# A change to a kernel

A Trainium2 kernel in Tile. Each change is traced through the code before it is run; then its result is given, and at the end why.

## The inputs

From the reference program:

~~~python
D_MODEL = 1024
BATCH = 1
SEQ = 2048
DEPTH = 1
N_META = 16
SSM_WIDTH = D_MODEL // 2
SSM_GROUP = 16
SSM_GROUPS = SSM_WIDTH // SSM_GROUP
SSM_STATE = 64
MLSTM_WIDTH = D_MODEL // 2
MLSTM_HEADS = 4
MLSTM_HEAD_DIM = MLSTM_WIDTH // MLSTM_HEADS
MLSTM_CHUNK = 64
QK_CONV = 4
FFN_DIM = 2816
FFN_CONV = 3
NORM_EPS = 1e-6
PAD_LOG_INPUT_GATE = -1e4
IN_WIDTHS = (SSM_WIDTH, MLSTM_WIDTH, MLSTM_WIDTH, MLSTM_WIDTH, MLSTM_WIDTH, MLSTM_HEADS, MLSTM_HEADS, D_MODEL, D_MODEL)
IN_SPLITS = tuple(int(s) for s in np.cumsum(IN_WIDTHS)[:-1])
N_IN = int(sum(IN_WIDTHS))
kernel_name = 'hybrid_s5_mlstm_gated_trunk'
~~~

The reference program's inputs, by name, type and shape:

~~~text
x: float32 [1, 2048, 1024]
meta_tokens: float32 [16, 1024]
g_mix_pre: float32 [1, 1024]
g_mix_post: float32 [1, 1024]
w_in: float32 [1, 1024, 4616]
b_gates: float32 [1, 8]
ssm_lambda_re: float32 [1, 32, 64]
ssm_lambda_im: float32 [1, 32, 64]
ssm_b_re: float32 [1, 32, 64, 16]
ssm_b_im: float32 [1, 32, 64, 16]
ssm_c_re: float32 [1, 32, 16, 64]
ssm_c_im: float32 [1, 32, 16, 64]
ssm_d: float32 [1, 32, 16]
ssm_log_dt: float32 [1, 32]
w_ssm_glu: float32 [1, 512, 512]
w_qk_conv: float32 [1, 4, 1024]
b_qk_conv: float32 [1, 1024]
g_head_norm: float32 [1, 512]
w_branch_ssm: float32 [1, 512, 1024]
w_branch_mlstm: float32 [1, 512, 1024]
w_out: float32 [1, 1024, 1024]
g_ffn_pre: float32 [1, 1024]
g_ffn_post: float32 [1, 1024]
w_ffn_gate: float32 [1, 1024, 2816]
w_ffn_up: float32 [1, 1024, 2816]
w_ffn_conv: float32 [1, 3, 2816]
b_ffn_conv: float32 [1, 2816]
w_ffn_down: float32 [1, 2816, 1024]
~~~

## The kernel

This version passes the check below. Parts that the changes do not touch are left out, as marked.

~~~python
import math
from contextlib import ExitStack
import concourse.bass as bass
import concourse.tile as tile
from concourse import mybir
from concourse._compat import with_exitstack
from concourse.masks import make_identity
F32 = mybir.dt.float32
F32R = mybir.dt.float32r
I32 = mybir.dt.int32
AF = mybir.ActivationFunctionType
ALU = mybir.AluOpType
PSUM = bass.MemoryType.PSUM
DRAM = bass.MemoryType.DRAM
L = 2064
NM = 16
D = 1024
KD = 8
FF = 2816
NF = 22
EPS = 1e-6
MAGIC = 12582912.0
NEG = -1e30
C8 = 258
PS_BUFS = {"mm": 2, "ac": 4, "tp": 2}
OB = 10
QK_GAIN = 4.0 * math.sqrt(128.0)
class Small:
    def __init__(self, pl, prefix, bufs):
        self.pl, self.prefix, self.bufs = pl, prefix, bufs
    def tile(self, shape, dt, tag, name):
        return self.pl.tile(shape, dt, tag=self.prefix + tag, name=name, bufs=self.bufs)
def tok_tiles():
    yield 0, 0, NM
    for i in range(16):
        yield i + 1, NM + 128 * i, 128
# ... lines 37 to 46 left out
):
    nc = tc.nc
    S, V, G, P, T = nc.scalar, nc.vector, nc.gpsimd, nc.sync, nc.tensor
    def pool(stack, name, bufs=1, side=None, space=None):
        kw = {}
        if side:
            kw["side"] = side
        if space is not None:
            kw["space"] = space
        return stack.enter_context(tc.tile_pool(name=name, bufs=bufs, reuse_waits="tile", **kw))
    dp = pool(ctx, "scratch", space=DRAM)
    u_d = dp.tile([32, 8, 16, C8], F32, name="u_d")
    rs_d = dp.tile([17, 128], F32, name="rs_d")
    v_d = dp.tile([L, 512], F32, name="v_d")
    qk_d = dp.tile([8, 128, L], F32, name="qk_d")
    o_d = dp.tile([4, 128, L], F32, name="o_d")
    gab_d = dp.tile([16, 128, L], F32, name="gab_d")
    yb_d = dp.tile([L, 512], F32, name="yb_d")
    ys_d = dp.tile([32, 16, 8, C8], F32, name="ys_d")
    nmx_d = dp.tile([68, 128], F32, name="nmx_d")
    h1_d = dp.tile([L, D], F32, name="h1_d")
    h2_d = dp.tile([128, KD, L], F32, name="h2_d")
    o3_d = dp.tile([512, D], F32, name="o3_d")
    t13_d = dp.tile([128, 4, 1024], F32, name="t13_d")
    t42_d = dp.tile([128, 4, 1024], F32, name="t42_d")
    y_d = dp.tile([NF, 128, 2048], F32, name="y_d")
    s_d = dp.tile([8, 4, 128, 11, 128], F32, name="s_d")
    wt_d = dp.tile([2, 4, 128, 11, 256], F32, name="wt_d")
    yo_d = dp.tile([16, 128, 512], F32, name="yo_d")
    win_d = dp.tile([8, 128, 512], F32, name="win_d")
    tt_d = dp.tile([8, 128, 512], F32, name="tt_d")
    wo1_d = dp.tile([8, 128, 512], F32, name="wo1_d")
    e_d = dp.tile([8, 128, 4 * 66], F32, name="e_d")
    const = pool(ctx, "const")
    ident = const.tile([128, 128], F32, name="ident")
    make_identity(nc, ident)
    neghalf = const.tile([128, 8], F32, name="neghalf")
    V.memset(neghalf, -0.5)
    S.activation(neghalf[:, 1:2], neghalf[:, 0:1], AF.Copy)
    def bcast_row(dst, src_row):
        P.dma_start(out=dst, in_=src_row.partition_broadcast(dst.shape[0]))
    def rstd_of(pl, ssq, rows, n, scale):
        ms = pl.tile([128, n], F32, tag="ms", name="ms")
        V.tensor_scalar(ms[:rows], ssq[:rows], scale, EPS, ALU.mult, ALU.add)
        rs = pl.tile([128, n], F32, tag="rs", name="rs")
        G.tensor_tensor(rs[:rows], ms[:rows], neghalf[:rows, :n], ALU.pow)
        return rs
    g3 = const.tile([128, KD], F32, name="g3")
    halo = const.tile([128, NF, 2], F32, name="halo")
    cwf = const.tile([128, NF, 3], F32, name="cwf")
    cbf = const.tile([128, NF], F32, name="cbf")
    def ffn_constants():
        P.dma_start(out=g3, in_=g_ffn_pre)
        P.dma_start(out=cwf, in_=conv_f)
        P.dma_start(out=cbf, in_=b_f)
    def norm_rows(t, pl, t0, rows, post=None):
# ... lines 103 to 105 left out
        else:
            P.dma_start(out=xt, in_=x[t0 - NM:t0 - NM + 128, :])
            P.dma_start(out=hs, in_=o3_d[t0 - NM - 1536:t0 - NM - 1408, :])
            sq = pl.tile([128, 1], F32, tag="sqo", name="sqo")
# ... lines 110 to 114 left out
        ssq = pl.tile([128, 1], F32, tag="ssq", name="ssq")
# ... lines 116 to 118 left out
    def norm_cols(t, t0, rows):
        xt, hs = t[:, 0:D], t[:, D:2 * D]
        hr = xt.rearrange("p (k t) -> p k t", k=KD)
        per = 4 if rows > 64 else 8
        for q in range(8 // per):
            tp = pst("tp", [128, per, rows])
            for j in range(per):
                k = q * per + j
                T.transpose(tp[:, j, :], hs[:rows, k * 128:(k + 1) * 128], ident[:rows, :rows])
            ks = slice(q * per, q * per + per)
            V.tensor_tensor(hr[:, ks, :rows], tp, g3[:, ks].unsqueeze(2).to_broadcast([128, per, rows]), ALU.mult)
        P.dma_start(out=h2_d[:, :, t0:t0 + rows], in_=hr[:, :, :rows])
    def split_w(pl, ws, n, scale=1.0):
        wh = pl.tile([128, n], F32R, tag="wh", name="wh")
        wl = pl.tile([128, n], F32R, tag="wl", name="wl")
        S.activation(wh, ws, AF.Copy, scale=scale)
        if scale == 1.0:
            V.tensor_tensor(wl, ws, wh.bitcast(F32), ALU.subtract)
        else:
            V.scalar_tensor_tensor(wl, ws, scale, wh.bitcast(F32), ALU.mult, ALU.subtract)
        return wh, wl
    def load_w(pl, src, n, scale=1.0):
        ws = pl.tile([128, n], F32, tag="ws", name="ws")
        P.dma_start(out=ws, in_=src)
        wh, wl = split_w(pl, ws, n, scale)
        kt = n // 128
        r = "p (k f) -> p k f"
        return wh.rearrange(r, k=kt), wl.rearrange(r, k=kt)
    def mm3(ps, lh, ll, rh, rl, first, last):
        T.matmul(out=ps, lhsT=lh, rhs=rh, start=first, stop=False)
        T.matmul(out=ps, lhsT=lh, rhs=rl, start=False, stop=False)
        T.matmul(out=ps, lhsT=ll, rhs=rh, start=False, stop=last)
    def mm3x(ps, lh, ll, rh, rl, first, last):
        T.matmul(out=ps, lhsT=lh, rhs=rh, start=first, stop=False, skip_group_check=True)
        T.matmul(out=ps, lhsT=lh, rhs=rl, start=False, stop=False, skip_group_check=True)
        T.matmul(out=ps, lhsT=ll, rhs=rh, start=False, stop=last, skip_group_check=True)
    TN = [(0, 414), (414, 414), (828, 412), (1240, 412), (1652, 412)]
# ... lines 156 to 158 left out
    def pst(tag, shape):
        return psp.tile(shape, F32, tag=tag, name=tag, bufs=PS_BUFS[tag])
# ... lines 161 to 164 left out
    hTh = hp.tile([128, KD, L], F32R, name="hTh")
    hTl = hp.tile([128, KD, L], F32R, name="hTl")
    G_t = gp.tile([128, 17, 8], F32, name="G_t")
    V.memset(G_t, 0.0)
    RS = gp.tile([128, 17], F32, name="RS")
    V.memset(RS, 1.0)
    rb = gp.tile([128, L], F32, name="rb")
    tiles = list(tok_tiles())
    with ExitStack() as phV:
# ... lines 174 to 176 left out
        g1 = ap_.tile([128, KD], F32, name="g1", bufs=1)
        P.dma_start(out=g1, in_=g_mix_pre)
        vh1 = [dw.tile([128, D], F32R, tag="wh", name="vh1") for _ in range(2)]
        vl1 = [dw.tile([128, D], F32R, tag="wl", name="vl1") for _ in range(2)]
        vh0 = uw.tile([128, KD, 264], F32R, name="vh0")
        vl0 = uw.tile([128, KD, 264], F32R, name="vl0")
        wg = uw.tile([128, KD, 8], F32, name="wg")
        def split(hi, lo, w):
            S.activation(hi, w, AF.Copy)
            V.tensor_tensor(lo, w, hi.bitcast(F32), ALU.subtract)
        def v_weights(k):
            pl_, tag = (dw, "ws") if k < 4 else (ap_, "xt")
            ws = pl_.tile([128, D], F32, tag=tag, name="uws").rearrange("p (k n) -> p k n", k=2)
            P.dma_start(out=ws, in_=w_v[k * 128:(k + 2) * 128, :].rearrange("(k p) n -> p k n", k=2))
            split(vh0[:, k:k + 2, 8:264], vl0[:, k:k + 2, 8:264], ws[:, :, 0:256])
            v1 = lambda t: t[k // 4].rearrange("p (k n) -> p k n", k=4)[:, k % 4:k % 4 + 2]
            split(v1(vh1), v1(vl1), ws[:, :, 256:512])
        def h_piece(c0, n, k0, nk):
            xs = ap_.tile([128, 576], F32, tag="xs", name="xs", bufs=3)[:, :nk * n].rearrange("p (k c) -> p k c", k=nk)
            P.dma_start(out=xs, in_=h0_t[k0 * 128:(k0 + nk) * 128, c0:c0 + n].rearrange("(k p) c -> p k c", k=nk))
            for i in range(nk):
                k = k0 + i
                dh, dl = hTh[:, k, c0:c0 + n], hTl[:, k, c0:c0 + n]
                S.activation(dh, xs[:, i], AF.Copy, scale=g1[:, k:k + 1])
                V.scalar_tensor_tensor(dl, xs[:, i], g1[:, k:k + 1], dh.bitcast(F32), ALU.mult, ALU.subtract)
        def token_scale(i, t0, rows):
            xt = ap_.tile([128, D], F32, tag="xt", name="xt")
            P.dma_start(out=xt[:rows], in_=meta[0:NM, :] if i == 0 else x[t0 - NM:t0 - NM + 128, :])
            ssq = ap_.tile([128, 1], F32, tag="ssq", name="ssq")
            S.activation(xt[:rows], xt[:rows], AF.Square, accum_out=ssq[:rows])
            ms = ap_.tile([128, 1], F32, tag="ms", name="ms")
            V.tensor_scalar(ms[:rows], ssq[:rows], 1.0 / D, EPS, ALU.mult, ALU.add)
            G.tensor_tensor(RS[:rows, i:i + 1], ms[:rows], neghalf[:rows, 0:1], ALU.pow)
        def v_tile(i, t0, rows):
            R = slice(0, rows)
# ... lines 212 to 217 left out
            ev = uw.tile([128, 520], F32, tag="uev", name="uev", bufs=2)
# ... lines 219 to 225 left out
        P.dma_start(out=wg, in_=w_g.rearrange("(k p) n -> p k n", k=KD))
# ... lines 227 to 245 left out
        rsr = uw.tile([17, 128], F32, name="rsr", bufs=1)
        V.tensor_copy(rsr, tpr)
        P.dma_start(out=rs_d, in_=rsr)
        bcast_row(rb[:, 0:NM], rs_d[0:1, 0:NM])
        P.dma_start(out=rb[:, NM:L], in_=rs_d[1:17, :].rearrange("a t -> (a t)").partition_broadcast(128))
    def v_round(pl, dst, src):
        V.tensor_scalar(dst, src, MAGIC, None, ALU.add)
        V.tensor_scalar(dst, dst, MAGIC, None, ALU.subtract)
    def v_exp(pl, xin, n, pre):
        def t(nm, dt=F32):
            return pl.tile([128, n], dt, tag=pre + nm, name=pre + nm)
# ... lines 257 to 271 left out
        for src in (n1, nn):
# ... lines 273 to 277 left out
    def v_sincos(pl, th, n, pre):
        def t(nm):
            return pl.tile([128, n], F32, tag=pre + nm, name=pre + nm)
# ... lines 281 to 304 left out
    def dense_tiles(m, pieces=TN, tags=("mm",)):
        wh, wl = load_w(dw, w_m[m], D)
        for i, (n0, n) in enumerate(pieces):
            ps = pst(tags[i % len(tags)], [128, n])
            for k in range(KD):
                mm3(ps, wh[:, k], wl[:, k], hTh[:, k, n0:n0 + n], hTl[:, k, n0:n0 + n], k == 0, k == KD - 1)
            yield n0, n, ps
    TG = [(NM - 2 + 410 * i, 410) for i in range(5)]
    def dense_gate(m, pl, dst):
        for n0, n, ps in dense_tiles(m, TG):
            ev = pl.tile([128, 414], F32, tag="ev", name="ev")
            V.tensor_tensor(ev[:, :n], ps, rb[:, n0:n0 + n], ALU.mult)
            S.activation(ev[:, :n], ev[:, :n], AF.Tanh, scale=0.5)
            P.dma_start(out=dst[:, n0:n0 + n], in_=ev[:, :n])
    def dense_u(m, pl):
        for n0, n, ps in dense_tiles(28 + m, [(344 * i, 344) for i in range(6)], ("ac", "mm")):
            if n0 % 1032 == 0:
                ut = pl.tile([128, 8, 129], F32, tag="ut", name="ut")
            c0 = (n0 % 1032) // 8
            V.tensor_tensor(ut[:, :, c0:c0 + 43], ps.rearrange("p (c j) -> p j c", j=8),
                            rb[:, n0:n0 + n].rearrange("p (c j) -> p j c", j=8), ALU.mult)
            if n0 % 1032 == 688:
                h0 = n0 // 1032 * 129
                for g in range(8):
                    P.dma_start(out=u_d[m * 8 + g, :, :, h0:h0 + 129].rearrange("j h c -> h j c"),
                                in_=ut[g * 16:(g + 1) * 16])
    def ssm(pl):
        def load_blk(blk):
            wi = pl.tile([128, 4, 128], F32, tag="wi", name="wi")
            tt = pl.tile([128, 4, 128], F32, tag="tt", name="tt")
            w1 = pl.tile([128, 4, 128], F32, tag="w1", name="w1")
            et = pl.tile([128, 4, 66], F32, tag="et", name="et", bufs=2)
            for dst, src in ((wi, win_d), (tt, tt_d), (w1, wo1_d)):
                P.dma_start(out=dst.rearrange("p g c -> p (g c)"), in_=src[blk])
            P.dma_start(out=et.rearrange("p g a -> p (g a)"), in_=e_d[blk])
            ug = pl.tile([128, 4, C8], F32, tag="ug", name="ug", bufs=2)
            P.dma_start(out=ug, in_=u_d[blk * 4:blk * 4 + 4].rearrange("g j h c -> (j h) g c"))
            return wi, tt, w1, et, ug
        nxt = load_blk(0)
        for blk in range(8):
            wi, tt, w1, et, ug = nxt
            for g in range(4):
                cc = pl.tile([128, 17, 16], F32, tag="cc", name="cc", bufs=2)
                ss = pl.tile([128, 17, 16], F32, tag="ss", name="ss", bufs=2)
                tb = pl.tile([128, 17, 16], F32, tag="tb", name="tb")
# ... lines 350 to 362 left out
                vs = pl.tile([128, C8], F32, tag="vs", name="vs")
                S.activation(vs[0:64], vp[64:128], AF.Copy)
                S.activation(vs[64:128], vp[0:64], AF.Copy)
                a1 = pl.tile([128, C8], F32, tag="a1", name="a1", bufs=2)
# ... lines 367 to 369 left out
                xr = pl.tile([128, C8], F32, tag="xr", name="xr")
                V.tensor_tensor_scan(xr, R8[:, blk * 4 + g:blk * 4 + g + 1].to_broadcast([128, C8]), a1, 0.0,
                                     ALU.mult, ALU.add)
                xc = pl.tile([128, C8], F32, tag="xc", name="xc", bufs=2)
                xs = pl.tile([128, C8], F32, tag="xs", name="xs", bufs=2)
# ... lines 375 to 383 left out
                yo = pl.tile([128, C8], F32, tag="yo", name="yo", bufs=3)
# ... lines 385 to 388 left out
    def dense_qk(m, pl, wt, bt):
        prev = None
        for n0, n, ps in dense_tiles(m):
            buf = pl.tile([128, 3 + 414], F32, tag="buf", name="buf", bufs=3)
# ... lines 393 to 398 left out
            c = pl.tile([128, 414], F32, tag="c", name="c", bufs=2)
# ... lines 400 to 402 left out
            t = pl.tile([128, 414], F32, tag="t", name="t", bufs=2)
# ... lines 404 to 406 left out
    def mlstm(pl):
        ghb = pl.tile([128, 512], F32, tag="ghb", name="ghb", bufs=1)
# ... lines 409 to 411 left out
        for c, t0, rows in tok_tiles():
            qt = pl.tile([128, 4, 128], F32, tag="qt", name="qt")
            kt = pl.tile([128, 4, 128], F32, tag="kt", name="kt")
            vt = pl.tile([128, 4, 129], F32, tag="vt", name="vt")
            nm = pl.tile([128, 4, 128], F32, tag="nm", name="nm")
            R = slice(0, rows)
# ... lines 418 to 427 left out
            arg = pl.tile([128, 4, 128], F32, tag="arg", name="arg")
# ... lines 429 to 435 left out
            kw = pl.tile([128, 4, 128], F32, tag="kw", name="kw")
            V.tensor_tensor(kw[R], tp, colv(W_t)[R].unsqueeze(2).to_broadcast([rows, 4, 128]), ALU.mult)
            if cst is not None:
                qs = pl.tile([128, 4, 128], F32, tag="qs", name="qs")
# ... lines 440 to 442 left out
            ssq = pl.tile([128, 4], F32, tag="ssq", name="ssq")
            dn = pl.tile([128, 4], F32, tag="dn", name="dn")
            junk = pl.tile([128, 128], F32, tag="junk", name="junk")
# ... lines 446 to 460 left out
            ms = pl.tile([128, 4], F32, tag="ms", name="ms")
# ... lines 462 to 464 left out
            rs = pl.tile([128, 4], F32, tag="rs", name="rs")
            G.tensor_tensor(rs[R], ms[R], neghalf[R, 0:4], ALU.pow)
            V.tensor_tensor(rs[R], rs[R], dn[R], ALU.mult)
            yb = pl.tile([128, 512], F32, tag="yb", name="yb")
# ... lines 469 to 472 left out
            if c < 16:
                cn = pl.tile([128, 4, 129], F32, tag="cst", name="cst")
# ... lines 475 to 491 left out
    A_t = gp.tile([128, 68], F32, name="A_t")
    W_t = gp.tile([128, 68], F32, name="W_t")
    EM_t = gp.tile([128, 68], F32, name="EM_t")
    DM_t = gp.tile([128, 2, 68], F32, name="DM_t")
    mask = gp.tile([128, 128], F32, name="mask")
# ... lines 497 to 499 left out
    with ExitStack() as phG:
        gw = pool(phG, "gwork", side="right")
        bg = gw.tile([128, 8], F32, name="bg")
        bcast_row(bg, b_gates)
        gb_ = gw.tile([128, 8, 17], F32, name="gb_")
# ... lines 505 to 507 left out
        naf = gw.tile([128, 68], F32, name="naf")
        V.scalar_tensor_tensor(naf, f, -1.0, f, ALU.mult, ALU.min)
        e = v_exp(gw, naf, 68, "ge")
        s = gw.tile([128, 68], F32, name="s")
# ... lines 512 to 514 left out
        s2 = gw.tile([128, 68], F32, name="s2")
        V.tensor_tensor(s2, s, s, ALU.mult)
        q = gw.tile([128, 68], F32, name="q")
# ... lines 518 to 521 left out
        lf = gw.tile([128, 4, 17], F32, name="lf")
        li = gw.tile([128, 4, 17], F32, name="li")
# ... lines 524 to 527 left out
        for r0, c0, c1 in ((128, 1, 17), (NM, 0, 1)):
# ... lines 529 to 534 left out
        lr = gw.tile([68, 2, 128], F32, name="lr")
        V.tensor_copy(lr, tpr)
        zr = gw.tile([68, 128], F32, name="zr")
        V.memset(zr, 0.0)
        b = gw.tile([68, 128], F32, name="b")
        V.tensor_tensor_scan(b, lr[:, 1, :], zr, 0.0, ALU.add, ALU.add)
        A = gw.tile([68, 128], F32, name="A")
        V.tensor_tensor(A, lr[:, 0, :], b, ALU.subtract)
        cm = gw.tile([68, 128], F32, name="cm")
# ... lines 544 to 547 left out
        row = gw.tile([1, 2, 68], F32, name="row")
        V.tensor_copy(row, tpc)
        mrow = gw.tile([1, 4, 18], F32, name="mrow")
# ... lines 551 to 554 left out
        row2 = gw.tile([1, 3, 4, 17], F32, name="row2")
# ... lines 556 to 559 left out
        ones = gw.tile([1, 128], F32, name="ones")
# ... lines 561 to 569 left out
        mcs = gw.tile([68, 2], F32, name="mcs")
        V.tensor_copy(mcs, mc)
        nmE = gw.tile([68, 1], F32, name="nmE")
        V.tensor_scalar(nmE, mcs[:, 1:2], -1.0, None, ALU.mult)
        mx = gw.tile([68, 128], F32, name="mx")
        V.tensor_scalar(mx, cm, mcs[:, 0:1], None, ALU.max)
        nmx = gw.tile([68, 128], F32, name="nmx")
        V.tensor_scalar(nmx, mx, -1.0, None, ALU.mult)
        P.dma_start(out=nmx_d, in_=nmx)
        em = gw.tile([68, 128], F32, name="em")
        V.tensor_tensor(em, b, mx, ALU.add)
        S.activation(em, em, AF.Exp, scale=-1.0)
        V.tensor_scalar(em, em, QK_GAIN, None, ALU.mult)
        wr = gw.tile([68, 128], F32, name="wr")
        S.activation(wr, A, AF.Exp, bias=nmE)
# ... lines 585 to 591 left out
    R8 = gp.tile([128, 32], F32, name="R8")
    with ExitStack() as phS:
        sp = pool(phS, "sprep")
        def t32(nm):
            return sp.tile([128, 32], F32, tag=nm, name=nm)
        lre, lim, ldt = t32("lre"), t32("lim"), t32("ldt")
        P.dma_start(out=lre, in_=lam_re)
        P.dma_start(out=lim, in_=lam_im)
        P.dma_start(out=ldt, in_=log_dt)
        sg = sp.tile([128, 1], F32, name="sg")
        V.memset(sg[0:64], 1.0)
        V.memset(sg[64:128], -1.0)
        nsg = sp.tile([128, 1], F32, name="nsg")
# ... lines 605 to 612 left out
        sn, cs = v_sincos(sp, th, 32, "sc")
        def bc(a, n=16):
            return a.unsqueeze(2).to_broadcast([128, 32, n])
        def cmul_into(pl, oc, os_, ac, as_, bc_, bs_, n):
            u = pl.tile([128, 32, 8], F32, tag="cmu", name="cmu", bufs=2)[:, :, 0:n]
            V.tensor_tensor(oc, ac, bc_, ALU.mult)
            V.tensor_tensor(u, as_, bs_, ALU.mult)
            V.tensor_tensor(oc, oc, u, ALU.subtract)
            u = pl.tile([128, 32, 8], F32, tag="cmu", name="cmu", bufs=2)[:, :, 0:n]
            V.tensor_tensor(os_, ac, bs_, ALU.mult)
            V.tensor_tensor(u, as_, bc_, ALU.mult)
            V.tensor_tensor(os_, os_, u, ALU.add)
        def powers(pl, Xc, Xs, top):
            n = 1
            while n < top:
                m = min(n, top - n)
                bcv = lambda a: a[:, :, n:n + 1].to_broadcast([128, 32, m])
                cmul_into(pl, Xc[:, :, n + 1:n + m + 1], Xs[:, :, n + 1:n + m + 1], Xc[:, :, 1:m + 1],
                          Xs[:, :, 1:m + 1], bcv(Xc), bcv(Xs), m)
                n += m
# ... lines 633 to 635 left out
        with ExitStack() as phE:
            ep = pool(phE, "eprep")
            Eo = ep.tile([128, 32, 66], F32, name="Eo")
# ... lines 639 to 656 left out
        Pc = sw.tile([128, 32, 9], F32, name="Pc")
        Ps = sw.tile([128, 32, 9], F32, name="Ps")
# ... lines 659 to 662 left out
        den, t1, t2 = t32("den"), t32("t1"), t32("t2")
# ... lines 664 to 680 left out
        Pcr = sw.tile([128, 32, 8], F32, name="Pcr")
        Psr = sw.tile([128, 32, 8], F32, name="Psr")
# ... lines 683 to 685 left out
        def big(nm, tag):
            return sw.tile([128, 32, 16], F32, tag=tag, name=nm)
        Bt, Bs, w1 = big("Bt", "x0"), big("Bs", "x1"), big("w1", "x2")
        bb, bs, Ct, Cs = big("bb", "bb"), big("bs", "bs"), big("Ct", "Ct"), big("Cs", "Cs")
        for dst, src in ((Bt, sb), (Bs, sb_sw), (Ct, sc), (Cs, sc_sw)):
# ... lines 691 to 698 left out
        CA = big("CA", "x0")
        V.tensor_scalar(CA, Ct, sg, None, ALU.mult)
        shf = sw.tile([128, 240], F32, name="shf")
# ... lines 702 to 705 left out
        P.dma_start(out=dcol[112:128, :], in_=ssm_d)
        dd = big("dd", "x2")
        V.tensor_tensor(dd, bc(dcol), ident[:, 112:128].unsqueeze(1).to_broadcast([128, 32, 16]), ALU.mult)
        for blk in range(8):
            gs = slice(blk * 4, blk * 4 + 4)
            shp = [128, 4, 8, 16]
            def pw(a, j0):
                return a[:, gs, j0:j0 + 8].unsqueeze(3).to_broadcast(shp)
            def col(a):
                return a[:, gs, :].unsqueeze(2).to_broadcast(shp)
            def comb(dst, pa, ca, pb, cb, eng):
                tmp = sw.tile(shp, F32, tag="cmb", name="cmb")
                eng.tensor_tensor(dst, pa, ca, ALU.mult)
                eng.tensor_tensor(tmp, pb, cb, ALU.mult)
                eng.tensor_tensor(dst, dst, tmp, ALU.subtract)
            WB = sw.tile(shp, F32, tag="WB", name="WB")
            comb(WB, pw(Pcr, 0), col(bb), pw(Psr, 0), col(bs), V)
            W1 = sw.tile([128, 4, 16, 8], F32, tag="W1", name="W1")
# ... lines 724 to 731 left out
            wi = sw.tile([128, 512], F32, tag="wi0", name="wi")
            S.activation(wi, tpw.rearrange("p g c -> p (g c)"), AF.Copy)
            P.dma_start(out=win_d[blk], in_=wi)
            if blk % 2 == 0:
                ks = sw.tile([128, 2, 4, 16], F32, tag="ks", name="ks")
            V.tensor_tensor(ks[:, blk % 2], kp, dd[:, gs, :], ALU.add)
            if blk % 2:
# ... lines 739 to 745 left out
                for b2 in range(2):
                    ttt = sw.tile([128, 4, 16, 8], F32, tag="ttt", name="ttt")
# ... lines 748 to 758 left out
    with ExitStack() as ph:
        pl = pool(ph, "qk", bufs=1)
        wt = pl.tile([128, 8, 4], F32, name="wt")
        bt = pl.tile([128, 8], F32, name="bt")
        P.dma_start(out=wt, in_=conv_qk)
        P.dma_start(out=bt, in_=b_qk)
# ... lines 765 to 770 left out
    def mk_tile(dt=F32):
        return mk.tile([128, 4 * 520], dt, tag="mk", name="mk", bufs=3)
# ... lines 773 to 782 left out
    def tr4(src, t0, rows):
        yt = cz.tile([128, 520], F32, tag="ya", name="yt", bufs=2)[:, :512]
        P.dma_start(out=yt[:rows], in_=src[t0:t0 + rows, :])
        tp = pst("tp", [128, 4, rows])
        for j in range(4):
            T.transpose(tp[:, j, :], yt[:rows, j * 128:(j + 1) * 128], ident[:rows, :rows])
        return tp
    def front_a(b):
        cs, nc_ = (1, 65) if b == 0 else (2 + 64 * b, 64)
# ... lines 792 to 796 left out
        for m in range(4):
            yt = cz.tile([128, 520], F32, tag="ya", name="ya", bufs=2).rearrange("p (j c) -> p j c", j=8)
# ... lines 799 to 814 left out
    c1 = pool(phH, "c1", side="right")
    cr = pool(phC, "cr")
    cp = pool(phC, "cp")
    g2b = cp.tile([128, D], F32, name="g2b")
    bcast_row(g2b, g_mix_post)
    def t4(i):
        return c1.tile([128, 4, 514], F32R, tag=f"t{i}", name=f"t{i}")
    yb2, y2 = {}, {}
    def glu(b):
# ... lines 824 to 826 left out
        for m in range(4):
# ... lines 828 to 830 left out
            for p0, pn in pieces:
# ... lines 832 to 834 left out
                tg = cr.tile([128, 512], F32, tag="tg", name="tg", bufs=2)
# ... lines 836 to 840 left out
    def front_b(b):
        ts, n, pieces, rowt = blkC[b]
        ybh, ybl = t4(6), t4(7)
        for c0, rows in rowt:
            cl = slice(c0, c0 + rows)
            ot = cz.tile([128, 4, 128], F32, tag="ot", name="ot", bufs=3)
            P.dma_start(out=ot[:, :, :rows], in_=o_d[:, :, ts + c0:ts + c0 + rows].rearrange("m p t -> p m t"))
            tp = tr4(yb_d, ts + c0, rows)
            V.scalar_tensor_tensor(ot[:, :, :rows], ot[:, :, :rows], 1.0, tp, ALU.add, ALU.mult)
            S.activation(ybh[:, :, cl], ot[:, :, :rows], AF.Copy)
            V.tensor_tensor(ybl[:, :, cl], ot[:, :, :rows], ybh[:, :, cl].bitcast(F32), ALU.subtract)
        yb2[b] = (ybh, ybl)
    mg = {}
    def branches(b):
# ... lines 855 to 858 left out
        for m in range(8):
            bah, bal = load_w(dw, w_ba[m], D, 0.25)
            (bh, bl), (ah, al) = ((bah[:, i:i + 4], bal[:, i:i + 4]) for i in (0, 4))
            gat = cr.tile([128, 2, 514], F32, tag="gat", name="gat", bufs=2)
# ... lines 863 to 881 left out
    def out_proj(b):
# ... lines 883 to 885 left out
        for nh in range(2):
# ... lines 887 to 889 left out
            for k in range(KD):
                if k % 2 == 0:
                    ws = dw.tile([128, D], F32, tag="ws", name="ws")
# ... lines 893 to 900 left out
            for i, (c0, rows) in enumerate(rowt):
                o = cp.tile([128, 512], F32, tag="o0", name="o0", bufs=OB)
# ... lines 903 to 910 left out
    def out_post(b, i):
        ts, n, pieces, rowt = blkC[b]
        c0, rows = rowt[i]
        o2 = [op[b][i, nh] for nh in range(2)]
        ssq = cp.tile([128, 2], F32, tag="ssq2", name="ssq2", bufs=4)
        for nh in range(2):
            jk = cp.tile([128, 512], F32, tag="jk", name="jk", bufs=2)
            S.activation(jk[:rows], o2[nh][:rows], AF.Square, accum_out=ssq[:rows, nh:nh + 1])
        sq = cp.tile([128, 1], F32, tag="sq", name="sq", bufs=4)
        V.tensor_tensor(sq[:rows], ssq[:rows, 0:1], ssq[:rows, 1:2], ALU.add)
        rs = rstd_of(cp, sq, rows, 1, 1.0 / D)
        src = meta[14:16, :] if rows == 2 else x[ts + c0 - NM:ts + c0 - NM + rows, :]
        for hh in range(2):
            cs_ = slice(hh * 512, hh * 512 + 512)
            xt = cp.tile([128, 512], F32, tag="xh", name="xh", bufs=3)
# ... lines 926 to 930 left out
    def norm_block(b, pl):
        for c0, rows in blkC[b][3]:
            t = mk_tile()
            norm_rows(t, pl, blkC[b][0] + c0, rows)
            norm_cols(t, blkC[b][0] + c0, rows)
    WX = (514, 512)
    def op_load(p, hf, half):
        w = WX[p]
        t = mk_tile()[:, 0:4 * w].rearrange("p (k c) -> p k c", k=2)
        ks = slice(4 * half + 2 * hf, 4 * half + 2 * hf + 2)
        if p == 0:
            G.memset(t[:, :, 0:2], 0.0)
            P.dma_start(out=t[:, :, 2:2 * w], in_=h2_d[:, ks, 14:14 + 2 * w - 2])
        else:
            P.dma_start(out=t, in_=h2_d[:, ks, 1040:1040 + 2 * w])
        return t[:, :, 0:w], t[:, :, w:2 * w]
    def op_split(op, p, hf, src):
        hi, lo = (o[:, 2 * hf:2 * hf + 2, 0:WX[p]] for o in op)
        S.activation(hi, src, AF.Copy)
        V.tensor_tensor(lo, src, hi.bitcast(F32), ALU.subtract)
# ... lines 951 to 963 left out
    def ops_second(p, op, last):
        op.update({5: (t4(8), t4(9)), 4: (t4(10), t4(11)), 3: last()})
        for hf in range(2):
            b11, b12 = op_load(p, hf, 0)
            b21, b22 = op_load(p, hf, 1)
            V.tensor_tensor(b11, b12, b11, ALU.subtract)
            op_split(op[5], p, hf, b11)
            V.tensor_tensor(b12, b22, b11, ALU.subtract)
            V.tensor_tensor(b21, b21, b12, ALU.subtract)
            op_split(op[4], p, hf, b21)
            op_split(op[3], p, hf, b22)
    def sums_piece(hf):
        t1, t2 = (mk_tile()[:, 0:2048].rearrange("p (k c) -> p k c", k=2) for _ in range(2))
        for t, k0 in ((t1, 2 * hf), (t2, 4 + 2 * hf)):
# ... lines 978 to 987 left out
    def op_again(n, op, tiles):
        src = {1: h2_d[:, 0:4, 1040:1552], 2: h2_d[:, 4:8, 1040:1552], 3: h2_d[:, 4:8, 1552:2064],
               5: t13_d[:, :, 0:512], 7: t13_d[:, :, 512:1024], 4: t42_d[:, :, 0:512], 6: t42_d[:, :, 512:1024]}[n]
        t = mk_tile()[:, 0:2048].rearrange("p (k c) -> p k c", k=4)
        P.dma_start(out=t, in_=src)
        op[n] = tiles
        for hf in range(2):
            op_split(op[n], 1, hf, t[:, 2 * hf:2 * hf + 2])
    def down_weight_sums(nh, k):
        kn = min(2, 11 - k)
# ... lines 998 to 1009 left out
        for b in range(4):
            P.dma_start(out=wt_d[nh, b, :, k:k + kn, :], in_=t[:, :, b])
    def down_input_sums(p, m):
        t = mk_tile()[:, 0:2048]
        for h in range(2):
            P.dma_start(out=t[:, h * 1024:h * 1024 + 1024], in_=y_d[m + 11 * h, :, p * 1024:(p + 1) * 1024])
        yield
        a11, a21, a12, a22 = (t[:, i * 512:i * 512 + 512] for i in range(4))
        V.tensor_tensor(a22, a21, a22, ALU.add)
        V.tensor_tensor(a21, a11, a21, ALU.subtract)
        V.tensor_tensor(a11, a22, a11, ALU.subtract)
        V.tensor_tensor(a12, a12, a11, ALU.subtract)
        yield
        for i, a in enumerate((a11, a21, a12, a22)):
            P.dma_start(out=s_d[p * 4:p * 4 + 4, i, :, m, :].rearrange("j p t -> p j t"),
                        in_=a.rearrange("p (j t) -> p j t", j=4))
    def weight_op(out_, n, pl, tag, src):
        t = pl.tile([128, 2, 512], F32R, tag=tag, name=f"w{n}")
        S.activation(t[:, 0], src, AF.Copy)
        V.tensor_tensor(t[:, 1], src, t[:, 0].bitcast(F32), ALU.subtract)
        out_[n] = t.rearrange("p a (k f) -> p a k f", k=4)
    def weights_first(m, s):
        wg = dw.tile([128, D], F32, tag="ws", name="wg")
        P.dma_start(out=wg, in_=w_gate[m])
        wu = dw.tile([128, D], F32, tag="ws", name="wu")
        P.dma_start(out=wu, in_=w_up[m])
        a11, a12, a21, a22 = wg[:, 0:512], wg[:, 512:D], wu[:, 0:512], wu[:, 512:D]
# ... lines 1037 to 1066 left out
    w0 = weights_first(0, [cz.tile([128, 520], F32, tag="ya", name="s", bufs=2)[:, 0:512] for _ in range(2)]
                       + [cz.tile([128, 512], F32, tag="ot", name="s", bufs=3)])
# ... lines 1069 to 1073 left out
    def q4(i):
        return hq.tile([128, 4, 514], F32R, tag=f"q{i}", name=f"q{i}")
# ... lines 1076 to 1079 left out
    def weights(m):
        return weights_first(m, [du.tile([128, 512], F32, tag=f"s{i}", name=f"s{i}") for i in (1, 2, 3)])
    def weights_second(out_, s1, s2, a11, a12, a21, a22):
        weight_op(out_, 5, dx, "w5", s1)
        weight_op(out_, 4, dx, "w4", a22)
        s4 = du.tile([128, 512], F32, tag="s3", name="s4")
        V.tensor_tensor(s4, a12, s2, ALU.subtract)
        weight_op(out_, 3, dx, "w3", s4)
        return out_
    def ffn_unit(p, m, op, wt, then=None):
        w = WX[p]
        gp_ = du.tile([128, 1028], F32, tag="gp", name="gp")
# ... lines 1092 to 1095 left out
        def piece(p0, pn):
            def prod(ps, n, first):
                for k in range(4):
                    mm3x(ps, wt[n][:, 0, k], wt[n][:, 1, k], op[n][0][:, k, p0:p0 + pn], op[n][1][:, k, p0:p0 + pn],
                         first and k == 0, k == 3)
            A, B = pst("ac", [128, pn]), pst("mm", [128, pn])
            u1 = du.tile([128, 512], F32, tag="u1", name="u1", bufs=2)[:, 0:pn]
            u2 = dx.tile([128, 512], F32, tag="u2", name="u2", bufs=2)[:, 0:pn]
            u3 = dx.tile([128, 512], F32, tag="u3", name="u3", bufs=2)[:, 0:pn]
# ... lines 1105 to 1112 left out
            yield
# ... lines 1114 to 1116 left out
            C = pst("ac", [128, pn])
# ... lines 1118 to 1139 left out
        for o0, o1 in ((0, xe), (xe, 1024)):
            c = dx.tile([128, 514], F32, tag="cc", name="cc", bufs=3)[:, 0:o1 - o0]
# ... lines 1142 to 1145 left out
            for at, u, pn in ups:
                a, e = max(at, 0), at + pn
                if o0 <= a and e <= o1:
                    V.tensor_tensor(c[:, a - o0:e - o0], c[:, a - o0:e - o0], u[:, a - at:pn], ALU.mult)
            P.dma_start(out=y_d[m, :, p * 1024 + o0:p * 1024 + o1], in_=c)
    s1, s2 = (du.tile([128, 512], F32, tag=f"s{i}", name=f"s{i}") for i in (1, 2))
# ... lines 1152 to 1157 left out
    wsum, piece_at = list(range(12)), [None]
    def piece_turn(new):
        if piece_at[0]:
            next(piece_at[0], None)
        piece_at[0] = new
        if new:
            next(new)
    def piece_sums():
        if piece_at[0]:
            next(piece_at[0])
    def turn():
        nxt.append(weights(0))
        for i, n in enumerate((1, 6, 2, 7)):
            op_again(n, op1, (t4(2 * i), t4(2 * i + 1)))
# ... lines 1172 to 1197 left out
    ORDER = (1, 6, 2, 7, 5, 4, 3)
    wmain, wrest = {}, {}
    def down_src(nh, n, k0, k1):
        if n in (1, 2, 3):
            r0 = 11 * (n > 1)
            c0 = nh * 512 + 256 * (n == 3)
            return w_down[(r0 + k0) * 128:(r0 + k1) * 128, c0:c0 + 256].rearrange("(k p) n -> p k n", k=k1 - k0)
        return wt_d[nh, {5: 0, 7: 1, 4: 2, 6: 3}[n], :, k0:k1, :]
    def places(n):
        i = ORDER.index(n)
        pair = (t4(2 * i), t4(2 * i + 1)) if i < 6 else (q4(0), q4(1))
        wmain[n] = [t.rearrange("p a b -> p (a b)")[:, 0:2048] for t in pair]
    def split(hi, lo, raw):
        S.activation(hi, raw, AF.Copy)
        V.tensor_tensor(lo, raw, hi.bitcast(F32), ALU.subtract)
    def main_split(n, h, raw):
        split(*(t[:, h * 1024:h * 1024 + 1024] for t in wmain[n]), raw)
    def turn_down():
        for n in ORDER[:6]:
            t = mk_tile()[:, 0:2048]
            P.dma_start(out=t.rearrange("p (k n) -> p k n", k=8), in_=down_src(0, n, 0, 8))
            places(n)
            for h in range(2):
                main_split(n, h, t[:, h * 1024:h * 1024 + 1024])
    for m in range(NF):
        if m:
            wt = weights_second(*weights(m))
        i = m - 1 if m < 12 else m - 12
        piece_turn(down_input_sums(int(m >= 12), i) if m else None)
        ffn_unit(1, m, op1, wt, turn_down if m == NF - 1 else None)
        piece_sums()
    piece_turn(None)
    phX.close()
    phM.close()
    phW.close()
    if stop == "D":
        return
    dn = pool(ctx, "dn")
    PR = [(nh, j, n) for nh in range(2) for j in range(8) for n in ORDER]
    raw_of, st_of = {}, {}
    def raw_tile():
        return dn.tile([128, 1408], F32, tag="raw", name="raw", bufs=3)
    def st_load(i):
        if i >= len(PR):
            return
        nh, j, n = PR[i]
        raw_of[i] = raw_tile()
        dst = raw_of[i].rearrange("p (m t) -> p m t", m=11)
        if n in (1, 2, 4):
            c0 = j // 4 * 1024 + j % 4 * 128 + 512 * (n == 4)
            m0 = 11 * (n != 1)
            P.dma_start(out=dst, in_=y_d[m0:m0 + 11, :, c0:c0 + 128].rearrange("m p t -> p m t"))
        else:
            P.dma_start(out=dst, in_=s_d[j, {6: 0, 7: 1, 3: 2, 5: 3}[n]])
    turn_ = [0]
    def st_split(i):
        if i >= len(PR):
            return
        turn_[0] += 1
        st = dn.tile([128, 2, 1408], F32R, tag=f"st{turn_[0] % 2}", name="st")
        split(st[:, 0], st[:, 1], raw_of.pop(i))
        st_of[i] = st.rearrange("p a (m t) -> p a m t", m=11)
    def main_piece(nh, n, h):
        raw = raw_tile()[:, 0:1024]
        P.dma_start(out=raw.rearrange("p (k n) -> p k n", k=4), in_=down_src(nh, n, 4 * h, 4 * h + 4))
        if h == 0:
            places(n)
        main_split(n, h, raw)
    def rest_piece(nh, n):
        raw = raw_tile()[:, 0:768]
        P.dma_start(out=raw.rearrange("p (k n) -> p k n", k=3), in_=down_src(nh, n, 8, 11))
        wrest[n] = dn.tile([128, 2, 768], F32R, tag=f"x{n}", name=f"x{n}")
        split(wrest[n][:, 0], wrest[n][:, 1], raw)
    def last_sums():
        t1, t2 = (raw_tile()[:, 0:1024] for _ in range(2))
        for h, t in ((0, t1), (1, t2)):
            P.dma_start(out=t, in_=y_d[10 + 11 * h, :, 1024:2048])
        a11, a21, a12, a22 = t1[:, 0:512], t1[:, 512:1024], t2[:, 0:512], t2[:, 512:1024]
        V.tensor_tensor(a22, a21, a22, ALU.add)
        V.tensor_tensor(a21, a11, a21, ALU.subtract)
        V.tensor_tensor(a11, a22, a11, ALU.subtract)
        V.tensor_tensor(a12, a12, a11, ALU.subtract)
        for i, a in enumerate((a11, a21, a12, a22)):
            P.dma_start(out=s_d[4:8, i, :, 10, :].rearrange("j p t -> p j t"),
                        in_=a.rearrange("p (j t) -> p j t", j=4))
    def moving(n, part, k):
        if k < 8:
            return wmain[n][part][:, k * 256:k * 256 + 256]
        return wrest[n][:, part, (k - 8) * 256:(k - 7) * 256]
    def half_gains(nh):
        g = dn.tile([128, 512], F32, tag="g4", name="g4")
        bcast_row(g, g_ffn_post[:, nh * 512:(nh + 1) * 512])
        return g
    sq4 = {}
    later = []
    def down_unit(nh, j, g4):
        tl = (j // 4 * 8 + j % 4, j // 4 * 8 + j % 4 + 4)
        o = [dn.tile([128, 512], F32, tag="o", name="o", bufs=3) for _ in range(2)][::-1]
        if nh == 0:
            for t in tl:
                sq4[t] = dn.tile([128, 4], F32, tag=f"sq{t}", name="sq4")
        def prod(ps, n, first):
            i = PR.index((nh, j, n))
            st_load(i + 3)
            for f in before(i):
                f()
            st_split(i + 1)
            st = st_of.pop(i)
            for k in range(11):
                mm3x(ps, st[:, 0, k], st[:, 1, k], moving(n, 0, k), moving(n, 1, k), first and k == 0, k == 10)
            if n in (1, 3):
                while later:
                    later.pop(0)()
        def done(row, col, src):
            dst = o[row][:, col * 256:col * 256 + 256]
            jk = pst("tp", [128, 256])
            S.activation(jk, src, AF.Square, accum_out=sq4[tl[row]][:, nh * 2 + col:nh * 2 + col + 1])
            V.tensor_tensor(dst, src, g4[:, col * 256:col * 256 + 256], ALU.mult)
        A, B = pst("ac", [128, 256]), pst("mm", [128, 256])
# ... lines 1317 to 1325 left out
        C = pst("ac", [128, 256])
# ... lines 1327 to 1339 left out
        else:
            for t, ot in zip(tl, o):
                later.append(lambda t=t, ot=ot: P.dma_start(out=yo_d[t], in_=ot))
    def finish(t, o1):
        sm = dn.tile([128, 1], F32, tag="sm", name="sm", bufs=2)
        V.tensor_reduce(out=sm, in_=sq4[t], op=ALU.add, axis=mybir.AxisListType.X)
        rs = rstd_of(Small(dn, "r", 2), sm, 128, 1, 1.0 / D)
        y0 = dn.tile([128, 512], F32, tag="y0", name="y0")
        P.dma_start(out=y0, in_=yo_d[t])
        for hh, src in ((1, o1), (0, y0)):
            cs_ = slice(hh * 512, hh * 512 + 512)
            ht = dn.tile([128, 512], F32, tag="ht", name="ht")
            P.dma_start(out=ht, in_=h1_d[NM + t * 128:NM + (t + 1) * 128, cs_])
            V.scalar_tensor_tensor(src, src, rs, ht, ALU.mult, ALU.add)
            later.append(lambda cs_=cs_, src=src: P.dma_start(out=out[t * 128:(t + 1) * 128, cs_], in_=src))
    first_i, last_i = PR.index((0, 7, 1)), PR.index((1, 0, 1))
    def before(i):
        nh, j, n = PR[i]
        f = []
        if i < 6:
            q = ORDER[i + 1]
            f = [lambda: rest_piece(0, q)]
            if i in (3, 4):
                f.append(lambda: main_piece(0, 3, i - 3))
        elif i in (9, ):
            f = [last_sums]
        elif first_i < i < last_i + 7:
            f = second[cut[i - first_i - 1]:cut[i - first_i]]
        return f
    second = [f for n in ORDER for f in (lambda n=n: main_piece(1, n, 0), lambda n=n: main_piece(1, n, 1),
                                         lambda n=n: rest_piece(1, n))]
    cut = [0, 0, 2, 3, 5, 6, 8, 9, 12, 14, 16, 18, 21, 21]
    st_load(0)
    st_split(0)
    st_load(1)
    st_load(2)
    rest_piece(0, 1)
    g4 = half_gains(0)
    for nh in range(2):
# ... lines 1379 to 1391 left out
    def stat(mat, k):
        n = mat.shape[1] // 128
        return mat.reshape(k, 128, n, 128).transpose(2, 1, 0, 3).reshape(n, 128, k * 128)
# ... lines 1395 to 1397 left out
    st = lambda p, s: np.concatenate([p, s], axis=0)
# ... lines 1399 to 1434 left out
def kernel(**inputs):
# ... lines 1436 to 1442 left out
    for name, a in layouts(inputs).items():
        a = _np.ascontiguousarray(a)
        arrays[f"in_{name}_dram"] = a
        args.append(nc.dram_tensor(f"in_{name}_dram", a.shape, _mybir.dt.from_np(a.dtype), kind="ExternalInput").ap())
    args.append(nc.dram_tensor("out_0_dram", (2048, 1024), _mybir.dt.float32, kind="ExternalOutput").ap())
# ... lines 1448 to 1452 left out
~~~

## The check

Each version is built for the chip and then run in the instruction-level simulator with its race detector on. The run must end, and the outputs must be finite and agree with the reference within bounds. A version can fail by a data race, a semaphore race, a deadlock, NaN or inf, wrong values, a read of memory that it has not written, or a refusal by the build. The simulator fills memory that was never written with NaN and refuses most reads of bytes that still belong to an earlier tile. Tile gives a tile its slot at its first write; tiles of one tag take their slots in the order in which the code first writes them, while other ready work may be reordered; a deadlock over slots is found when the kernel is built. The race detector takes semaphore waits and drains, with what follows from them, as order. Queue order serves between TensorE's matmuls and transposes, except in the row-tile case below; on another engine it does not order a compute instruction's write after an earlier compute instruction's read, whatever the distance. It also counts as data races, when nothing orders them, two engines on one PSUM bank and 32-partition quadrant, reads included; two matmuls from different row tiles of one tiling mode into one bank and quadrant; and two Pool instructions in which different Q7 cores both read or both write the same 16 partitions, the cores being counted from each operand's start partition. A wait on an engine's compute instruction covers its earlier compute instructions. Most reads of SBUF or PSUM bytes last written under another tensor's name are refused, padding included.

## Change 1, to the kernel above

~~~diff
--- before.py
+++ after.py
@@ -1008,7 +1008,7 @@
         V.tensor_tensor(b21, b21, b22, ALU.subtract)
         yield
         for b in range(4):
-            P.dma_start(out=wt_d[nh, b, :, k:k + kn, :], in_=t[:, :, b])
+            S.dma_start(out=wt_d[nh, b, :, k:k + kn, :], in_=t[:, :, b])
     def down_input_sums(p, m):
         t = mk_tile()[:, 0:2048]
         for h in range(2):
@@ -1021,7 +1021,7 @@
         V.tensor_tensor(a12, a12, a11, ALU.subtract)
         yield
         for i, a in enumerate((a11, a21, a12, a22)):
-            P.dma_start(out=s_d[p * 4:p * 4 + 4, i, :, m, :].rearrange("j p t -> p j t"),
+            S.dma_start(out=s_d[p * 4:p * 4 + 4, i, :, m, :].rearrange("j p t -> p j t"),
                         in_=a.rearrange("p (j t) -> p j t", j=4))
     def weight_op(out_, n, pl, tag, src):
         t = pl.tile([128, 2, 512], F32R, tag=tag, name=f"w{n}")
@@ -1086,6 +1086,7 @@
         V.tensor_tensor(s4, a12, s2, ALU.subtract)
         weight_op(out_, 3, dx, "w3", s4)
         return out_
+    late_y = []
     def ffn_unit(p, m, op, wt, then=None):
         w = WX[p]
         gp_ = du.tile([128, 1028], F32, tag="gp", name="gp")
@@ -1110,6 +1111,8 @@
             yield
             prod(A, 2, False)
             S.activation(gp_[:, x0 + p0:x0 + p0 + pn], A, AF.Copy)
+            while late_y:
+                late_y.pop(0)()
             yield
             prod(B, 7, False)
             V.tensor_tensor(u3, B, u1, ALU.add)
@@ -1147,7 +1150,7 @@
                 a, e = max(at, 0), at + pn
                 if o0 <= a and e <= o1:
                     V.tensor_tensor(c[:, a - o0:e - o0], c[:, a - o0:e - o0], u[:, a - at:pn], ALU.mult)
-            P.dma_start(out=y_d[m, :, p * 1024 + o0:p * 1024 + o1], in_=c)
+            late_y.append(lambda o0=o0, o1=o1, c=c: S.dma_start(out=y_d[m, :, p * 1024 + o0:p * 1024 + o1], in_=c))
     s1, s2 = (du.tile([128, 512], F32, tag=f"s{i}", name=f"s{i}") for i in (1, 2))
     V.tensor_tensor(s1, w0[5], w0[6], ALU.add)
     V.tensor_tensor(s2, s1, w0[3], ALU.subtract)
@@ -1222,11 +1225,13 @@
     for m in range(NF):
         if m:
             wt = weights_second(*weights(m))
-        i = m - 1 if m < 12 else m - 12
-        piece_turn(down_input_sums(int(m >= 12), i) if m else None)
+        i = m - 1 if m < 12 else m - 13
+        piece_turn(down_input_sums(int(m > 12), i) if m not in (0, 12) else None)
         ffn_unit(1, m, op1, wt, turn_down if m == NF - 1 else None)
         piece_sums()
     piece_turn(None)
+    while late_y:
+        late_y.pop(0)()
     phX.close()
     phM.close()
     phW.close()
@@ -1235,51 +1240,63 @@
     dn = pool(ctx, "dn")
     PR = [(nh, j, n) for nh in range(2) for j in range(8) for n in ORDER]
     raw_of, st_of = {}, {}
-    def raw_tile():
-        return dn.tile([128, 1408], F32, tag="raw", name="raw", bufs=3)
-    def st_load(i):
-        if i >= len(PR):
-            return
-        nh, j, n = PR[i]
-        raw_of[i] = raw_tile()
-        dst = raw_of[i].rearrange("p (m t) -> p m t", m=11)
-        if n in (1, 2, 4):
-            c0 = j // 4 * 1024 + j % 4 * 128 + 512 * (n == 4)
-            m0 = 11 * (n != 1)
-            P.dma_start(out=dst, in_=y_d[m0:m0 + 11, :, c0:c0 + 128].rearrange("m p t -> p m t"))
-        else:
-            P.dma_start(out=dst, in_=s_d[j, {6: 0, 7: 1, 3: 2, 5: 3}[n]])
+    def raw_tile(n):
+        return dn.tile([128, 768], F32, tag="raw", name="raw", bufs=5)[:, 0:n]
+    nxt_load = [0]
+    def st_loads(upto):
+        while nxt_load[0] <= min(upto, len(PR) - 1):
+            i = nxt_load[0]
+            nxt_load[0] += 1
+            nh, j, n = PR[i]
+            raw_of[i] = []
+            for k0, k1 in ((0, 6), (6, 11)):
+                raw = raw_tile((k1 - k0) * 128)
+                raw_of[i].append(raw)
+                dst = raw.rearrange("p (m t) -> p m t", m=k1 - k0)
+                if n in (1, 2, 4):
+                    c0 = j // 4 * 1024 + j % 4 * 128 + 512 * (n == 4)
+                    m0 = 11 * (n != 1)
+                    P.dma_start(out=dst, in_=y_d[m0 + k0:m0 + k1, :, c0:c0 + 128].rearrange("m p t -> p m t"))
+                else:
+                    P.dma_start(out=dst, in_=s_d[j, {6: 0, 7: 1, 3: 2, 5: 3}[n], :, k0:k1, :])
     turn_ = [0]
     def st_split(i):
         if i >= len(PR):
             return
         turn_[0] += 1
         st = dn.tile([128, 2, 1408], F32R, tag=f"st{turn_[0] % 2}", name="st")
-        split(st[:, 0], st[:, 1], raw_of.pop(i))
+        for raw, c0, c1 in zip(raw_of.pop(i), (0, 768), (768, 1408)):
+            split(st[:, 0, c0:c1], st[:, 1, c0:c1], raw)
         st_of[i] = st.rearrange("p a (m t) -> p a m t", m=11)
-    def main_piece(nh, n, h):
-        raw = raw_tile()[:, 0:1024]
-        P.dma_start(out=raw.rearrange("p (k n) -> p k n", k=4), in_=down_src(nh, n, 4 * h, 4 * h + 4))
-        if h == 0:
-            places(n)
-        main_split(n, h, raw)
-    def rest_piece(nh, n):
-        raw = raw_tile()[:, 0:768]
-        P.dma_start(out=raw.rearrange("p (k n) -> p k n", k=3), in_=down_src(nh, n, 8, 11))
-        wrest[n] = dn.tile([128, 2, 768], F32R, tag=f"x{n}", name=f"x{n}")
-        split(wrest[n][:, 0], wrest[n][:, 1], raw)
-    def last_sums():
-        t1, t2 = (raw_tile()[:, 0:1024] for _ in range(2))
-        for h, t in ((0, t1), (1, t2)):
-            P.dma_start(out=t, in_=y_d[10 + 11 * h, :, 1024:2048])
-        a11, a21, a12, a22 = t1[:, 0:512], t1[:, 512:1024], t2[:, 0:512], t2[:, 512:1024]
+    w_wait = []
+    def w_load(nh, n, part):
+        k0, k1 = ((0, 3), (3, 6), (6, 8), (8, 11))[part]
+        raw = raw_tile((k1 - k0) * 256)
+        P.dma_start(out=raw.rearrange("p (k n) -> p k n", k=k1 - k0), in_=down_src(nh, n, k0, k1))
+        w_wait.append((n, part, raw))
+    def w_splits():
+        while w_wait:
+            n, part, raw = w_wait.pop(0)
+            if part == 3:
+                wrest[n] = dn.tile([128, 2, 768], F32R, tag=f"x{n}", name=f"x{n}")
+                split(wrest[n][:, 0], wrest[n][:, 1], raw)
+                continue
+            if part == 0:
+                places(n)
+            cs = slice(part * 768, min(part * 768 + 768, 2048))
+            split(*(t[:, cs] for t in wmain[n]), raw)
+    def last_sums(m):
+        a11, a21, a12, a22 = (dn.tile([128, 512], F32, tag=tg, name=tg, bufs=nb)
+                              for tg, nb in (("y0", 1), ("ht", 1), ("o", 3), ("ls", 1)))
+        for h, c, t in ((0, 0, a11), (0, 1, a21), (1, 0, a12), (1, 1, a22)):
+            P.dma_start(out=t, in_=y_d[m + 11 * h, :, 1024 + 512 * c:1536 + 512 * c])
         V.tensor_tensor(a22, a21, a22, ALU.add)
         V.tensor_tensor(a21, a11, a21, ALU.subtract)
         V.tensor_tensor(a11, a22, a11, ALU.subtract)
         V.tensor_tensor(a12, a12, a11, ALU.subtract)
         for i, a in enumerate((a11, a21, a12, a22)):
-            P.dma_start(out=s_d[4:8, i, :, 10, :].rearrange("j p t -> p j t"),
-                        in_=a.rearrange("p (j t) -> p j t", j=4))
+            later.append(lambda i=i, a=a: S.dma_start(out=s_d[4:8, i, :, m, :].rearrange("j p t -> p j t"),
+                                                      in_=a.rearrange("p (j t) -> p j t", j=4)))
     def moving(n, part, k):
         if k < 8:
             return wmain[n][part][:, k * 256:k * 256 + 256]
@@ -1298,10 +1315,12 @@
                 sq4[t] = dn.tile([128, 4], F32, tag=f"sq{t}", name="sq4")
         def prod(ps, n, first):
             i = PR.index((nh, j, n))
-            st_load(i + 3)
+            st_split(i + 1)
+            w_splits()
+            turning = i < 7 or first_i <= i < last_i + 7
+            st_loads(i + 2 if turning else i + 3)
             for f in before(i):
                 f()
-            st_split(i + 1)
             st = st_of.pop(i)
             for k in range(11):
                 mm3x(ps, st[:, 0, k], st[:, 1, k], moving(n, 0, k), moving(n, 1, k), first and k == 0, k == 10)
@@ -1339,7 +1358,7 @@
             finish(tl[0], o[0])
         else:
             for t, ot in zip(tl, o):
-                later.append(lambda t=t, ot=ot: P.dma_start(out=yo_d[t], in_=ot))
+                later.append(lambda t=t, ot=ot: S.dma_start(out=yo_d[t], in_=ot))
     def finish(t, o1):
         sm = dn.tile([128, 1], F32, tag="sm", name="sm", bufs=2)
         V.tensor_reduce(out=sm, in_=sq4[t], op=ALU.add, axis=mybir.AxisListType.X)
@@ -1351,29 +1370,27 @@
             ht = dn.tile([128, 512], F32, tag="ht", name="ht")
             P.dma_start(out=ht, in_=h1_d[NM + t * 128:NM + (t + 1) * 128, cs_])
             V.scalar_tensor_tensor(src, src, rs, ht, ALU.mult, ALU.add)
-            later.append(lambda cs_=cs_, src=src: P.dma_start(out=out[t * 128:(t + 1) * 128, cs_], in_=src))
+            later.append(lambda cs_=cs_, src=src: S.dma_start(out=out[t * 128:(t + 1) * 128, cs_], in_=src))
     first_i, last_i = PR.index((0, 7, 1)), PR.index((1, 0, 1))
     def before(i):
         nh, j, n = PR[i]
         f = []
-        if i < 6:
-            q = ORDER[i + 1]
-            f = [lambda: rest_piece(0, q)]
-            if i in (3, 4):
-                f.append(lambda: main_piece(0, 3, i - 3))
-        elif i in (9, ):
-            f = [last_sums]
+        if i < 5:
+            f = [lambda: w_load(0, ORDER[i + 2], 3)]
+            if i in (1, 2, 3):
+                f.append(lambda: w_load(0, 3, i - 1))
+        elif i in (9, 16):
+            f = [lambda: last_sums(9 + i // 16)]
         elif first_i < i < last_i + 7:
             f = second[cut[i - first_i - 1]:cut[i - first_i]]
         return f
-    second = [f for n in ORDER for f in (lambda n=n: main_piece(1, n, 0), lambda n=n: main_piece(1, n, 1),
-                                         lambda n=n: rest_piece(1, n))]
-    cut = [0, 0, 2, 3, 5, 6, 8, 9, 12, 14, 16, 18, 21, 21]
-    st_load(0)
+    second = [lambda n=n, part=part: w_load(1, n, part) for n in ORDER for part in range(4)]
+    cut = [0, 2, 4, 6, 8, 10, 12, 14, 16, 19, 22, 25, 28, 28]
+    st_loads(0)
     st_split(0)
-    st_load(1)
-    st_load(2)
-    rest_piece(0, 1)
+    w_load(0, 1, 3)
+    w_load(0, 6, 3)
+    st_loads(1)
     g4 = half_gains(0)
     for nh in range(2):
         if nh:
~~~

### Trace

1. The hunks, in diff order.
 - `down_weight_sums` and `down_input_sums`: stores to `wt_d` and `s_d` move from `P` to `S`.
 - `ffn_unit`: the `y_d` store becomes a closure in `late_y`, popped after `prod(A, 2, False)` of a later piece. It keeps a `cc` tile (bufs 3) alive.
 - Second-pass loop: the schedule of `down_input_sums` shifts by one; `late_y` is flushed before `phX.close()`.
 - `dn`: `raw` goes from 3 x 1408 to 5 x 768 floats; loads come in two parts, weights in four; `last_sums(m)` uses tags `y0`, `ht`, `o`, `ls`.
 - `prod`: splits first, then loads, then `before(i)`. The `yo_d` and `out` stores move to `S`.
 - `before`, `second`, `cut` and the prologue get new indices.

2. Are the stores legal on `S`? The Trainium skill's DMA page lists plain copies from SP or ACT as hardware-generated, with casts and accumulates left to GpSimd. These stores are F32 to F32, with SBUF sources and DRAM destinations. Shapes and descriptor counts are unchanged. Their order against V's writes and later readers is by Tile's tracked dependencies, not by queue. This closes.

3. Can `cc` run out of slots? A unit makes two `c` tiles at its end, `for o0, o1 in ((0, xe), (xe, 1024))`. The next unit's first piece pops both stores before that unit's own `c` tiles are written. At most two wait, against three slots. The lambda binds `o0`, `o1` and `c` as defaults; `m` and `p` belong to that call of `ffn_unit`. The stores left after unit (0,21) go out in unit (1,0), and those of (1,21) in the flush before the pools close. The hidden lines of `ffn_unit` are not guessed at.

4. Does any read of `y_d` now precede its store in code order? Unit u's store is emitted within unit u+1.
 - m=1: p=0, i=0 reads rows 0 and 11.
 - m=11: i=10 reads rows 10 and 21 of p=0; (0,21) was stored in unit (1,0).
 - m=12: `piece_turn(None)` finishes the earlier generator, and `piece_sums` does nothing.
 - m=13: p=1, i=0 reads rows 0 and 11; row 11 was stored in unit 12.
 - m=21: i=8 reads rows 8 and 19; row 19 was stored in unit 20.
 Rows i=9 and i=10 of p=1 remain. `before` gives `9 + i // 16`, so 9 at i=9 and 10 at i=16. All eleven are covered.

5. Are those last sums in `s_d` before j>=4 is loaded? i=9 is (0,1,2); its stores join `later` and are popped at i=13, n=3. i=16 is (0,2,2), popped at i=20. The first `s_d` load for j=4 is i=29, issued at i=26 by `st_loads(i + 3)`. The writes come first in code order, so the DRAM dependency holds.

6. Do the tiles of `last_sums` fit their slots? `y0` and `ht` have one slot each, and their other user, `finish`, comes in the second half. At i=16 the tiles of i=9 have had their last reads at i=13. For `o`: unit j=0's two tiles have their stores emitted at i=7, unit j=1 needs two, and `a12` needs one, so 3 of 3. `a12` is read last at i=13, before unit j=2. At i=16 unit j=1's stores went out at i=14, so the same count holds. The quarters match the old layout: `a11`, `a21` are the halves of row m, and `a12`, `a22` those of row m+11.

7. Does `raw` with 5 slots deadlock? Live tiles in code order:
 - Prologue: `st_loads(0)` 2, freed by `st_split(0)`; two `w_load`, then `st_loads(1)`: 4.
 - i=0: both splits free all four; 2 for `st_loads(2)` plus 1: 3. i=1, 2, 3: 2+2 = 4. i=4: 3. i=5, 6: 2.
 - i=7: `st_split(8)`, then loads 9 and 10: 4. Steady state: two freed and two taken, 4.
 - i=49: `turning` holds; 51 is already loaded, so nothing is loaded; live 2.
 - i=50: 51 is split, 52 loaded (2), `second[0:2]` (2): 4.
 - i=58: `cut[8]=16` to `cut[9]=19` gives 3 weights plus 2: 5 of 5. i=59, 60, 61: also 5.
 - i=62: `cut[12:14]` is 28, 28, so 2. i=63: loads 65 and 66, live 4.
 Every first write finds a slot freed by an earlier line; no cycle follows.

8. Are weights ready before use and kept until their last use? First half: n=3 parts 0 to 2 load at i=1, 2, 3, split by i=4, used at i=6. Rests load at i for `ORDER[i + 2]` and split at i+1. Rests 1 and 6 split at i=0 before the matmuls.
 Second half: n=1 loads at 50 and 51, split by 52, used at 56; its old value was last read at 49. n=6: split by 54, old read 50, used 57. n=7: split by 58, used 59. n=5: its last part loads at 59, splits at 60 before use at 60. n=4: split by 61, used 61. n=3: split by 62, used 62, old read 55. No early overwrite and no late fill appears.

9. Shapes. State parts are 6x128=768 and 5x128=640 columns, matching `(0, 768), (768, 1408)`. Weight parts are 768, 768, 512 and 768 columns; `min(part * 768 + 768, 2048)` gives 512 for part 2. Only loaded columns of `raw` are read.

10. Does `dn` still fit? Raw 15360, `st0`/`st1` 22528, seven `x` tags 43008, `o` 6144, and `g4`, `y0`, `ht`, `ls` 8192: 95232 bytes. Small tiles rounded to 32 bytes: 16 `sq` 512 and six others 192, giving 95936. `t0` to `t11` take 12 x 8224 = 98688, `q0`/`q1` 16448, constants about 1152. The total is 212224 against about 212,800, so about 600 bytes remain if no other pool stays open. Growth is 512 bytes. The SBUF page gives the limit only as about 208 KiB, so some doubt stays.

11. Do the `S` stores form a cycle with ACT work? Each store waits on V results whose inputs precede it in code order, and `split` on `S` precedes the loads that reuse its slots. The serial code order satisfies every wait, so none follows.

12. Weighing. No certain fault was found. The tightest new access is the fifth `raw` slot at i=58 to 61, closed by `w_splits()` and `st_split(i + 1)` running before `st_loads`. What remains is the narrow SBUF margin, a build refusal if the estimate misses a pool. The forecast is a pass.

Verdict before the run: it passes the check (chance of passing: 84 in 100).

### Result

The version passed the check. It also gave the right result on a Trainium2 chip.

## Why change 1 passed

A near version produced NaN or inf:

~~~text
NonfiniteError: y_d_71 has 131072 nan elements, 100%
~~~

From that version to this one:

~~~diff
--- before.py
+++ after.py
@@ -1226,6 +1226,6 @@
         if m:
             wt = weights_second(*weights(m))
-        i = m - 1 if m < 12 else m - 12
-        piece_turn(down_input_sums(int(m >= 12), i) if m else None)
+        i = m - 1 if m < 12 else m - 13
+        piece_turn(down_input_sums(int(m > 12), i) if m not in (0, 12) else None)
         ffn_unit(1, m, op1, wt, turn_down if m == NF - 1 else None)
         piece_sums()
@@ -1286,9 +1286,9 @@
             cs = slice(part * 768, min(part * 768 + 768, 2048))
             split(*(t[:, cs] for t in wmain[n]), raw)
-    def last_sums():
+    def last_sums(m):
         a11, a21, a12, a22 = (dn.tile([128, 512], F32, tag=tg, name=tg, bufs=nb)
                               for tg, nb in (("y0", 1), ("ht", 1), ("o", 3), ("ls", 1)))
         for h, c, t in ((0, 0, a11), (0, 1, a21), (1, 0, a12), (1, 1, a22)):
-            P.dma_start(out=t, in_=y_d[10 + 11 * h, :, 1024 + 512 * c:1536 + 512 * c])
+            P.dma_start(out=t, in_=y_d[m + 11 * h, :, 1024 + 512 * c:1536 + 512 * c])
         V.tensor_tensor(a22, a21, a22, ALU.add)
         V.tensor_tensor(a21, a11, a21, ALU.subtract)
@@ -1296,5 +1296,5 @@
         V.tensor_tensor(a12, a12, a11, ALU.subtract)
         for i, a in enumerate((a11, a21, a12, a22)):
-            later.append(lambda i=i, a=a: S.dma_start(out=s_d[4:8, i, :, 10, :].rearrange("j p t -> p j t"),
+            later.append(lambda i=i, a=a: S.dma_start(out=s_d[4:8, i, :, m, :].rearrange("j p t -> p j t"),
                                                       in_=a.rearrange("p (j t) -> p j t", j=4)))
     def moving(n, part, k):
@@ -1380,6 +1380,6 @@
             if i in (1, 2, 3):
                 f.append(lambda: w_load(0, 3, i - 1))
-        elif i == 9:
-            f = [last_sums]
+        elif i in (9, 16):
+            f = [lambda: last_sums(9 + i // 16)]
         elif first_i < i < last_i + 7:
             f = second[cut[i - first_i - 1]:cut[i - first_i]]
~~~

The change could most easily break on the deferred `y_d` store. Unit m's store now sits in `late_y` and is issued inside unit m+1's `ffn_unit`, after that turn's `piece_turn` has already issued its loads.

In the near version, `i = m - 1 if m < 12 else m - 12` started `down_input_sums(1, 0)` at m=12. It loads `y_d[0]` and `y_d[11]`, columns 1024 to 2047. Unit 11's store was still waiting, so row 11 was DRAM that nothing had written: 128 x 1024 = 131072 elements, the count in the message, "100%". The message names `y_d`; that row 11 is the row is likely, as the first such load. Every later turn would also have read row m-1 too early.

This version starts no sum at m=12 and uses `m - 13`, so turn m reads rows m-13 and m-2, and row m-2 is stored in unit m-1. The pair this leaves, rows 9 and 20, goes to `last_sums(9 + i // 16)` at i=9; i=16 takes rows 10 and 21, after the `late_y` flush.

In the earlier passing kernel the same `m - 12` was safe because the store was a direct `P.dma_start` at the end of the unit. The rule is from the code: dependencies follow the order in which the code issues accesses, and the simulator fills unwritten memory with NaN.

The trace in hindsight. Step 4 decided it: it ran m=1, 11, 12, 13 and 21 and found every row's store issued before its read, with rows 9 and 10 left to `last_sums`. Steps 5 and 6 then closed the order and slots of those two calls. The pass settles step 10's doubt about the roughly 600 spare bytes: the build found space. Steps 3 and 6 rest partly on left-out lines of `ffn_unit` and `down_unit`, as to when the pieces and `done` run. The near version itself was not run on a chip in anything printed.

To carry over. When a DRAM store is deferred into the next loop turn, list for each turn which rows are loaded before the deferred store is issued, and check that the rows dropped from a shifted schedule are summed elsewhere.
